# A change to a kernel

A Trainium2 kernel in raw Bass. Each change is traced through the code before it is run; then its result is given, and at the end why.

## The inputs

From the reference program:

~~~python
D_MODEL = 1024
BATCH = 1
SEQ = 512
DEPTH = 1
DEC_BATCH = 8
DEC_SEQ = 1
PAST_LEN = 4096
PAGE_SIZE = 128
MIX_WIDTH = D_MODEL
POOL_WIDTH = MIX_WIDTH // 2
POOL_GROUPS = 4
POOL_GROUP_DIM = POOL_WIDTH // POOL_GROUPS
POOL_WINDOWS = (2, 4, 8, 16)
POOL_BUF = max(POOL_WINDOWS) - 1
MLSTM_WIDTH = MIX_WIDTH - POOL_WIDTH
MLSTM_HEADS = 4
MLSTM_HEAD_DIM = MLSTM_WIDTH // MLSTM_HEADS
MLSTM_CHUNK = 64
N_MEM = 256
CA_HEADS = 4
CA_HEAD_DIM = D_MODEL // CA_HEADS
N_GROUPS = 4
EXPERTS_PER_GROUP = 4
N_EXPERTS = N_GROUPS * EXPERTS_PER_GROUP
TOP_K = 2
D_EXPERT = D_MODEL // 4
ALPHA = (2 * DEPTH) ** 0.25
BETA = (8 * DEPTH) ** -0.25
LN_EPS = 1e-5
GATE_OFF = POOL_WIDTH + 4 * MLSTM_WIDTH
IN_COLS = GATE_OFF + 2 * MLSTM_HEADS
kernel_name = "hymba_pool_mlstm_memxattn_hmoe_step"
F32 = jnp.float32
~~~

The reference program's inputs, by name, type and shape:

~~~text
x_prompt: float32 [1, 512, 1024]
x_sample: float32 [8, 1, 1024]
mem_prompt: float32 [1, 256, 1024]
cache_pool: float32 [1, 8, 15, 512]
state_mlstm_C: float32 [1, 8, 4, 128, 128]
state_mlstm_n: float32 [1, 8, 4, 128]
state_mlstm_m: float32 [1, 8, 4]
cache_mem_k: float32 [1, 8, 256, 4, 256]
cache_mem_v: float32 [1, 8, 256, 4, 256]
emb_ln_g: float32 [1024]
emb_ln_b: float32 [1024]
w_in: float32 [1, 1024, 2568]
b_i: float32 [1, 4]
b_f: float32 [1, 4]
pool_w: float32 [1, 4, 128, 128]
pool_scale: float32 [1, 512]
mlstm_norm_g: float32 [1, 512]
w_out: float32 [1, 1024, 1024]
ln1_g: float32 [1, 1024]
ln1_b: float32 [1, 1024]
ca_wq: float32 [1, 1024, 1024]
ca_wk: float32 [1, 1024, 1024]
ca_wv: float32 [1, 1024, 1024]
ca_wo: float32 [1, 1024, 1024]
ln2_g: float32 [1, 1024]
ln2_b: float32 [1, 1024]
w_gr: float32 [1, 1024, 4]
b_gr: float32 [1, 4]
w_er: float32 [1, 1024, 16]
b_er: float32 [1, 16]
w_gate: float32 [1, 16, 1024, 256]
w_up: float32 [1, 16, 1024, 256]
w_down: float32 [1, 16, 256, 1024]
ln3_g: float32 [1, 1024]
ln3_b: float32 [1, 1024]
~~~

## The kernel

This version passes the check below. Parts that the changes do not touch are left out, as marked.

~~~python
import numpy as np
import concourse.bass as bass
from concourse import mybir
from contextlib import ExitStack
F32 = mybir.dt.float32
BF16 = mybir.dt.bfloat16
U32 = mybir.dt.uint32
I32 = mybir.dt.int32
ALU = mybir.AluOpType
ACT = mybir.ActivationFunctionType
AX = mybir.AxisListType.X
D = 1024
NP_, NS = 512, 8
NTOK = NP_ + NS
TR = 128
NT = 5
SAMPLES = 3
# ... lines 18 to 21 left out
KC = D // 128
# ... lines 23 to 27 left out
NE, NG, EG = 16, 4, 4
DE = 256
C = 128
NCH = -(-NTOK // C)
R = NCH * C
# ... lines 33 to 54 left out
LW = 3
# ... lines 56 to 59 left out
COLS = 396 + 128
# ... lines 61 to 63 left out
BIG = -3.0e38
NOROW = 4095
def rows_of(t):
    return NS if t == SAMPLES else TR
# ... lines 68 to 84 left out
        for n, lane, count, rank in PASS[p]:
# ... lines 86 to 96 left out
def layer_kernel(nc, a, o):
    (o_xp, o_xs, o_ppool, o_pC, o_pn, o_pm, o_pmk, o_pmv, o_spool, o_sC, o_sn, o_sm) = o
    ctx = ExitStack()
    with ctx:
        def sb(name, shape, dt=F32):
            return ctx.enter_context(nc.sbuf_tensor(name, shape, dt))
        def sem(name):
            return ctx.enter_context(nc.semaphore(name))
# ... lines 105 to 111 left out
        lst_d = dram("lst_d", [NE * R, LW], U32)
# ... lines 113 to 118 left out
        con = sb("con", [128, COLS])
# ... lines 120 to 142 left out
        ps = [ctx.enter_context(nc.psum_tensor(f"ps{i}", [128, 512], F32)) for i in range(8)]
        RING_A, RING_D, MBANK = ps[0:3], ps[3:6], ps[6:8]
        ident = con[:, 0:128]
        invc = con[:, 256:320].rearrange("p (g c) -> p g c", g=4)
        def view(lo, n, pat=None, **kw):
# ... lines 148 to 160 left out
        earlier = lambda b: BUF[:b].count(BUF[b])
# ... lines 162 to 167 left out
        memn = view(16878, 2048, "p (m d) -> p m d", m=2)
# ... lines 169 to 183 left out
        xturn = view(9376, NT * D, "p (t k q) -> p t k q", t=NT, k=KC)
        xg = view(6304, 3072, "p (s d) -> p s d", s=3)
        picks = view(6304, NT * C, "p (t c) -> p t c", t=NT)
        slots16 = con[:, 396:396 + C]
# ... lines 188 to 213 left out
        rt = smp[0:TR, 0:NT * 100].rearrange("p (t c) -> p t c", t=NT)
        lgT = smp[:, 512:512 + 2 * TR].rearrange("p (b c) -> p b c", b=2)
        Mb16 = sb("Mb16", [TR, NT, NE], BF16)
        dst = sb("dst", [TR, 2, NT], U32)
        tokg = smp[0:TR, 1024:1024 + 2 * LW * NT].rearrange("p (t k w) -> p t k w", t=NT, k=2)
        lists = smp[0:C, 1056:1056 + LW * NE].rearrange("p (e w) -> p e w", w=LW)
        list1 = smp[0:C, 1106:1106 + LW]
        flag = sb("flag", [1, 1], I32)
        turn = smp[0:1, 1001:1005]
        part3 = smp[:, 0:2 * NT].rearrange("p (t q) -> p t q", t=NT)
        mean3, square3 = smp[:, 16:16 + NT], smp[:, 24:24 + NT]
        sortc = smp[:, 2304:2304 + SORTC]
        lists2 = smp[:, 2400:2400 + LW * KCOL].rearrange("p (n w) -> p n w", w=LW)
        idx2 = smp[:, 2446:2446 + KCOL].bitcast(U32)
        chosen = smp[0:1, 2462:2462 + NSORT].bitcast(I32)
        eps = sb("eps", [128, 1])
        act_full, act_free, dve_full, dve_free = sem("act_full"), sem("act_free"), sem("dve_full"), sem("dve_free")
# ... lines 231 to 237 stand in the diff
        x3_centred, x3_scaled, last_ready, x_out, half_out = [sem(s) for s in ("x3_centred", "x3_scaled", "last_ready", "x_out", "half_out")]
        var_ready, rstd_ready = sem("var_ready"), sem("rstd_ready")
        out_done, beta_out = sem("out_done"), sem("beta_out")
        mk_out, mv_out, mask_out = sem("mk_out"), sem("mv_out"), sem("mask_out")
# ... lines 242 to 260 left out
        rt_act, rt_dve = sem("rt_act"), sem("rt_dve")
        mask_ready, dst_ready, lst_zero, lst_out, idx_in = [sem(s) for s in ("mask_ready", "dst_ready", "lst_zero", "lst_out", "idx_in")]
# ... lines 263 to 271 left out
        sortc_in, chosen_ready, idx2_ready, pick_known = [sem(s) for s in ("sortc_in", "chosen_ready", "idx2_ready", "pick_known")]
# ... lines 273 to 276 left out
        x3_in = [sem(f"x3_in{t}") for t in range(NT)]
# ... lines 278 to 314 left out
        def _(pe):
            na, nd = [0], [0]
            def bank_a():
                k = na[0]
                na[0] += 1
                if k >= 3:
                    pe.wait_ge(act_free, k - 2)
                return RING_A[k % 3]
            def bank_d():
                k = nd[0]
                nd[0] += 1
                if k >= 3:
                    pe.wait_ge(dve_free, k - 2)
                return RING_D[k % 3]
            mm = nc.tensor.matmul
# ... lines 330 to 333 left out
            def contract(out, lhs, rhs, n=KC):
                for k in range(n):
                    last = mm(out, lhs(k), rhs(k), start=(k == 0), stop=(k == n - 1))
                return last
            def project(name, cts, src=xT, groups=GRP):
                w = use_block(name)
                for ct in cts:
                    for c0, cn in groups:
                        bk = bank_a()
                        last = contract(bk[:, 0:cn], lambda k: w[:, k, ct * 128:ct * 128 + 128],
# ... lines 344 to 361 stand in the diff
                        else:
                            use_block(name)
                    last = mm(bk[:, :], memT[:, k, m * 128:m * 128 + 128], w[:, k, :], start=(k == 0), stop=(k == KC - 1))
                last.then_inc(act_full, 1)
                used[BI[name]] = (act_full, na[0])
                at["memory", name, m] = na[0]
            def transpose_cache():
                pe.wait_ge(cache_in, 16)
                bk = bank_d()
                n = NS * NPOOL
                for g in range(4):
                    last = nc.tensor.transpose(bk[:, g * n:g * n + n], cache[:, g * 128:g * 128 + 128], ident[0:n, 0:n])
                last.then_inc(dve_full, 1)
            def transpose_keys(m):
                pe.wait_ge(act_free, at["memory", "wk1", m])
                for q in range(2):
                    bk = bank_a()
                    for k in range(4):
                        last = nc.tensor.transpose(bk[:, k * 128:k * 128 + 128], mkn[:, m, (4 * q + k) * 128:(4 * q + k + 1) * 128], ident)
                    last.then_inc(act_full, 1)
            def transpose_x(t, ready, nth=None):
                pe.wait_ge(ready, t + 1 if nth is None else nth + 1)
                n = rows_of(t)
                for q in range(2):
                    bk = bank_a()
                    for k in range(4):
# ... lines 388 to 397 stand in the diff
            transpose_keys(0)
            memory_block("wv0", 1)
            transpose_keys(1)
            transpose_x(0, x0_ready)
            memory_block("wv1", 0)
            for t in (1, 2, 3):
                transpose_x(t, x0_ready)
            memory_block("wv1", 1)
            transpose_cache()
# ... lines 407 to 412 stand in the diff
                    for g in range(4):
                        k = 2 * g + j
                        last = mm(bk[32 * g:32 * g + 32, 0:cn], wg[:, 8 * k:8 * k + 32], xT[:, k, c0:c0 + cn], start=(j == 0), stop=(j == 1))
                last.then_inc(act_full, 1)
            gate_parts = na[0]
            project("q", range(1))
            pe.wait_ge(act_free, gate_parts)
            for c0, cn in GRP:
                bk = bank_a()
                mm(bk[0:36, 0:cn], con[:, 340:376], parts[:, c0:c0 + cn], start=True, stop=True).then_inc(act_full, 1)
            project("q", range(1, 4))
            project("k", range(4))
            qk_groups = na[0]
            w = use_block("v")
            for t in range(NQT):
                bk = bank_d()
                contract(bk[:, :], lambda k: xT[:, k, t * TR:t * TR + TR], lambda k: w[:, k, :]).then_inc(dve_full, 1)
            bk = bank_d()
            for k in range(KC):
                for h in range(H):
                    last = mm(bk[32 * h:32 * h + NS, 0:HD], xT[:, k, NP_:NTOK], w[:, k, h * HD:h * HD + HD], start=(k == 0), stop=(k == KC - 1))
# ... lines 434 to 443 left out
            nc.tensor.transpose(bk[0:NS, 44:48], frow[:, NP_:NTOK], ident[0:4, 0:4]).then_inc(dve_full, 1)
# ... lines 445 to 459 left out
            def scores(h):
                for t in range(NQT):
                    bk = bank_d()
                    mm(bk[:, 0:NP_ - t * TR], kT[:, h, t * TR:t * TR + TR], qT[:, h, t * TR:NP_], start=True, stop=True).then_inc(dve_full, 1)
# ... lines 464 to 528 left out
            for i, g in enumerate((2, 3, 1, 0)):
                pe.wait_ge(dif_done, i + 1)
                for c0, cn in GRP:
                    bk = bank_a()
                    mm(bk[:, 0:cn], poolw[:, g, :], uT[:, g, PADC + c0:PADC + c0 + cn], start=True, stop=True).then_inc(act_full, 1)
# ... lines 534 to 556 left out
            banks = []
            for name in WO:
                banks.append(bank_d())
                w = use_block(name)
                for k in (4, 5, 6, 2, 3, 1, 0):
                    if k == 2:
                        pe.wait_ge(act_free, na[0])
# ... lines 564 to 567 left out
            for name, bk in zip(WO, banks):
                w = wring[:, BI[name] % WR]
                mm(bk[0:TR, :], mixT[:, KC - 1, 0:TR], w[:, KC - 1, :], start=False, stop=True).then_inc(dve_full, 1)
# ... lines 571 to 591 left out
            pe.wait_ge(act_free, at["x2 rows", 2])
# ... lines 593 to 596 left out
            pe.wait_ge(act_free, na[0])
            project("wq0", range(4), groups=GRP[1:2])
            project("wq1", range(4), groups=GRP[1:2])
            pe.wait_ge(act_free, na[0])
# ... lines 601 to 607 left out
            pe.wait_ge(act_free, na[0])
# ... lines 609 to 669 left out
            def transpose_context():
                pe.wait_ge(ctx_copied, 1)
                bk = bank_a()
                for ec in range(2):
                    last = nc.tensor.transpose(bk[:, ec * 256:ec * 256 + 128], ctxs[:, ec * 128:ec * 128 + 128], ident)
                last.then_inc(act_full, 1)
                at["sample context"] = na[0]
            def router(t):
                n = rows_of(t)
                bk = bank_a()
                for j in range(2):
                    for g in range(4):
                        k = 2 * g + j
                        last = mm(bk[32 * g:32 * g + 32, 0:n], wr[:, 20 * k:20 * k + 32], xT[:, k, START[t]:START[t] + n], start=(j == 0), stop=(j == 1))
                last.then_inc(act_full, 1)
                at["router", t] = na[0]
            def router_rows(t, bk=None):
                n = rows_of(t)
                pe.wait_ge(act_free, at["router", t])
                bk = bk or bank_d()
                mm(bk[0:n, 0:20], lgT[:, t % 2, 0:n], con[:, 376:396], start=True, stop=True).then_inc(dve_full, 1)
                at.setdefault(("router rows", t), nd[0])
# ... lines 692 to 699 stand in the diff
                                  start=(i == 0), stop=(i == min(t, NT - 1)))
# ... lines 701 to 715 stand in the diff
            pe.wait_ge(act_free, contexts_early)
            WC = ("wc0", "wc1")
            rows_project(0, WC, ctxT)
            transpose_sample_scores()
            rows_project(1, WC[0:1], ctxT)
            transpose_sample_probs()
            transpose_x(0, x2_ready)
            rows_project(1, WC[1:2], ctxT, lambda: sample_context((0, 1, 2)))
            pe.wait_ge(act_free, at["x2 rows", 0])
# ... lines 725 to 728 left out
            transpose_x(1, x2_ready)
            sample_context((3, 4, 5))
            pe.wait_ge(act_free, at["x2 rows", 1])
            router(1)
            logits_bank = bank_d()
            at["router rows", 1] = nd[0]
# ... lines 735 to 738 left out
            count_choices(0)
            transpose_context()
            def samples_between():
                pe.wait_ge(act_free, at["sample context"])
                rows_samples(WC, ctxT)
            rows_project(4, WC[0:1], ctxT, samples_between)
# ... lines 745 to 771 stand in the diff
            def turn_rows(p):
                if p > 1:
                    pe.wait_ge(xgT_act, p)
                    pe.wait_ge(xgT_dve, p - 1)
                pe.wait_ge(xg_in[p % 3], 16 * -(-p // 3))
                for q in range(2):
                    for j in range(4):
                        kk = 4 * q + j
                        last = nc.tensor.transpose(ps[q][:, j * C:j * C + C], xg[:, p % 3, kk * 128:kk * 128 + 128], ident)
                    last.then_inc(xgT_full, 1)
            def columns(p):
                if len(PASS[p]) == 1:
                    return [(PASS[p][0][0] % WS, 0, C)]
# ... lines 785 to 849 left out
            for i, t in enumerate(LAST_NORM[1:]):
                pe.wait_ge(x3_in[t], 16)
                for q in range(2):
                    for c in range(2):
                        last = mm(ps[2 * i + q][:, :], ident, y_rows[:, t, c, q * 512:q * 512 + 512], start=(c == 0), stop=(c == 1))
                    last.then_inc(sum_full, 1)
        @block.sync
        def _(sp):
# ... lines 858 to 867 left out
                sp.dma_start(kvr[:, n % 3], kv_src[n].rearrange("(m p) h e -> p m (h e)", p=128)).then_inc(kv_in[n % 3], 16)
            def gate_up_load(e, n):
                s = n % WS
                sp.dma_start(gu[s][:, 0], one_expert(gate_w, e)).then_inc(gu_in[s], 16)
# ... lines 872 to 881 stand in the diff
                sp.dma_start(xn[:, t, :], xp[START[t]:START[t] + TR, :]).then_inc(x_in, 16)
            sp.dma_start(xn[0:NS, SAMPLES, :], a["x_sample"][:, 0, :]).then_inc(x_in, 16)
            sp.dma_start(gb[:, 0, :], a["emb_ln_g"].partition_broadcast(128)).then_inc(emb_in, 16)
            sp.dma_start(gb[:, 1, :], a["emb_ln_b"].partition_broadcast(128)).then_inc(emb_in, 16)
            block_load(2)
            sp.dma_start(cache, a["cache_pool"][0].rearrange("b r c -> (b r) c")).then_inc(cache_in, 16)
# ... lines 888 to 937 left out
            with sp.If(over > 0):
                sp.wait_ge(gu_full, NPASS)
                sp.wait_ge(lst_out, 16 * 2 * NT)
# ... lines 941 to 943 left out
                with sp.Fori(0, NE) as e:
# ... lines 945 to 948 left out
                    for c in range(NCH):
# ... lines 950 to 953 left out
                        sp.dma_start(list1.bitcast(U32).unsqueeze(1), lst_e[c * C:c * C + C, bass.ds(e, 1), :]).then_inc(ov_idx, 16)
                sp.wait_ge(ov_go, NE * NCH + 1)
# ... lines 956 to 960 left out
            sp.dma_start(o_xs.rearrange("b one d -> (b one) d"), y_rows[0:NS, SAMPLES, 0, :]).then_inc(x_out, 16)
# ... lines 962 to 977 left out
        def _(act):
            nf = [0]
            steps = [0]
            A = nc.scalar.activation
            def full():
                k = nf[0]
                nf[0] += 1
                act.wait_ge(act_full, k + 1)
                return RING_A[k % 3]
            def link(ins):
# ... lines 988 to 997 stand in the diff
                A(dstn[:, m, hf * 512:hf * 512 + 512], bk[:, :], ACT.Copy).then_inc(act_free, 1)
                act.wait_ge(act_free, nf[0])
                out = (o_pmk if name == "k" else o_pmv)[0, 0].rearrange("(m p) h e -> p m (h e)", p=128)
                act.dma_start(out[:, m, hf * 512:hf * 512 + 512], dstn[:, m, hf * 512:hf * 512 + 512]).then_inc(mk_out if name == "k" else mv_out, 16)
            def take_keys(m):
                for q in range(2):
                    bk = full()
                    A(mkT[:, 4 * q:4 * q + 4, m * 128:m * 128 + 128], bk[:, :].rearrange("p (k c) -> p k c", k=4), ACT.Copy).then_inc(act_free, 1)
            def take_x(t):
                n = rows_of(t)
                for q in range(2):
                    bk = full()
# ... lines 1010 to 1033 left out
            act.wait_ge(small_in, 16 * 13)
# ... lines 1035 to 1038 left out
            act.wait_ge(act_free, nf[0])
# ... lines 1040 to 1044 left out
            A(trow[:, 0:NP_], trow[:, 0:NP_], ACT.Exp, scale=-1.0).then_inc(rows_act, 1)
# ... lines 1046 to 1064 left out
            def take_og(cts):
                for ct in cts:
                    for c0, cn in GRP:
                        bk = full()
                        A(sgT[:, ct, c0:c0 + cn], bk[:, 0:cn], ACT.Exp, scale=-1.0).then_inc(act_free, 1)
            def finish_og(cts):
                act.wait_ge(act_free, nf[0])
                x = sgT[:, cts[0]:cts[1] + 1, :]
                link(A(x, x, ACT.Ln, bias=1.0))
                A(x, x, ACT.Exp, scale=-1.0).then_inc(sig_done, 1)
# ... lines 1075 to 1077 left out
            A(sg8[:, 20:24], sg8[:, 8:12], ACT.Exp, scale=-1.0).then_inc(sgate_exp, 1)
# ... lines 1079 to 1128 left out
            for n in range(NQ):
                bk = full()
                act.wait_ge(nmax_done, n + 1)
                A(Er[:, n % 4, :], bk[:, 0:NM], ACT.Exp, bias=mx4[:, n % 4:n % 4 + 1], accum_out=mx4[:, 4 + n % 4:5 + n % 4]).then_inc(act_free, 1)
# ... lines 1133 to 1141 left out
            A(Es, RING_D[(at["sample scores"] - 1) % 3][0:32, 0:NM], ACT.Exp, bias=mx4[0:32, 0:1], accum_out=mx4[0:32, 4:5]).then_inc(s_exp, 1)
            def take_router(t):
                n = rows_of(t)
                bk = full()
                if t >= 2:
                    act.wait_ge(dve_full, at["router rows", t - 2])
                A(lgT[:, t % 2, 0:n], bk[:, 0:n], ACT.Identity, bias=colv[:, 10:11]).then_inc(act_free, 1)
            def route_exp(n):
                r = rt[0:rows_of(n), n, :]
                act.wait_ge(rt_dve, 2 * n + 1)
                A(r[:, 20:24], r[:, 20:24], ACT.Exp, accum_out=r[:, 92:93]).then_inc(rt_act, 1)
                act.wait_ge(rt_dve, 2 * n + 2)
                A(r[:, 93:94], r[:, 93:94], ACT.Exp).then_inc(rt_act, 1)
# ... lines 1155 to 1161 left out
            def turn_x(t):
                n = rows_of(t)
                act.wait_ge(x2_ready, t + 1)
                A(xturn[0:n, t], xn[0:n, t, :].rearrange("p (q k) -> p k q", k=KC), ACT.Copy).then_inc(x2_turned, 1)
                act.wait_ge(x2_turned, t + 1)
                act.dma_start(x2_d[START[t]:START[t] + n, :], xturn[0:n, t].rearrange("p k q -> p (k q)")).then_inc(x2_out, 16)
# ... lines 1168 to 1174 left out
            route_exp(0)
# ... lines 1176 to 1178 left out
            route_exp(1)
            take_sample_context()
            take_sample_rows(cross_rows)
            at["cross rows"] = nf[0]
# ... lines 1183 to 1185 left out
            take_x(SAMPLES)
            route_exp(2)
            take_router(SAMPLES)
            turn_x(SAMPLES)
# ... lines 1190 to 1197 stand in the diff
                A(xgT[:, p % 3, 0:4, :], ps[0][:, :].rearrange("p (k c) -> p k c", k=4), ACT.Copy).then_inc(xgT_act, 1)
            def expert_exp(p):
                act.wait_ge(gu_full, p + 1)
                if p > 0:
                    act.wait_ge(hh_ready, p)
                A(sgm, GU[p % 2][:, 0:DE], ACT.Exp, scale=-1.0).then_inc(sgm_ready, 1)
            def expert_hidden(p):
                act.wait_ge(hT_full, p + 1)
                A(hT[:, p % 2], HT[p % 2][:, 0:2 * C].rearrange("p (f c) -> p f c", f=2), ACT.Copy).then_inc(hT_ready, 1)
            def expert_out(p):
# ... lines 1208 to 1211 left out
                A(ysb[:, p % 3, 0:512], ps[4][:, :], ACT.Copy, scale=entry(p)[:, 1:2]).then_inc(y_act, 1)
            act.wait_ge(x2_out, 16 * NT)
            for q in range(2):
                act.wait_ge(xgT_full, q + 1)
                last = A(xgT[:, 0, 4 * q:4 * q + 4, :], ps[6 + q][:, :].rearrange("p (k c) -> p k c", k=4), ACT.Copy)
# ... lines 1217 to 1233 left out
            with act.If(over > 0):
                act.wait_ge(y_full, NPASS)
                with act.Fori(0, NE * NCH) as n:
                    act.wait_ge(ov_pe, n * 4 + MULTIPLIED)
                    A(sgm, GU[0][:, 0:DE], ACT.Exp, scale=-1.0).then_inc(ov_sg, 1)
# ... lines 1239 to 1244 left out
            for i, t in enumerate(LAST_NORM):
# ... lines 1246 to 1248 left out
                A(squares[0:n, :], xn[0:n, t, :], ACT.Square, bias=mean3[0:n, t:t + 1], accum_out=square3[0:n, t:t + 1]).then_inc(x3_square, 1)
# ... lines 1250 to 1259 left out
        def _(dve):
            V = nc.vector
            nf = [0]
            steps = [0]
            def full():
                k = nf[0]
                nf[0] += 1
                dve.wait_ge(dve_full, k + 1)
                return RING_D[k % 3]
            def link(ins):
                steps[0] += 1
                ins.then_inc(dve_step, 1)
                dve.wait_ge(dve_step, steps[0])
# ... lines 1273 to 1297 left out
            dve.wait_ge(x_in, 80)
# ... lines 1299 to 1307 left out
            dve.wait_ge(con_in, 16)
# ... lines 1309 to 1335 left out
            dve.wait_ge(dve_free, nf[0])
# ... lines 1337 to 1340 left out
            V.tensor_tensor(sg8[:, 16:20], sg8[:, 24:28], sg8[:, 8:12], ALU.subtract).then_inc(sgate_dif, 1)
# ... lines 1342 to 1356 left out
            dve.wait_ge(dve_free, nf[0])
# ... lines 1358 to 1416 left out
            def pool_diff(g):
# ... lines 1418 to 1430 left out
                V.scalar_tensor_tensor(us, csum[:, g, :], 1.0 / w, us, ALU.mult, ALU.subtract).then_inc(dif_done, 1)
# ... lines 1432 to 1463 left out
            def take_logits(t):
                bk = full()
                n = rows_of(t)
                V.tensor_copy(rt[0:n, t, 0:20], bk[0:n, 0:20]).then_inc(dve_free, 1)
            def residual(t, signal, between=(), meanwhile=None):
                for q in range(2):
                    if q == 1:
                        for step in between:
                            step()
                    bk = full()
                    x = xn[:, t, q * 512:q * 512 + 512]
                    V.scalar_tensor_tensor(x, x, ALPHA, bk[:, :], ALU.mult, ALU.add).then_inc(dve_free, 1)
                    dve.wait_ge(dve_free, nf[0])
                    if q == 0:
                        statistics(t, 0)
                norm(t, signal, first_known=True, meanwhile=meanwhile)
            def residual_samples(rows, signal):
                dve.wait_ge(act_free, at[rows])
                x = xn[0:NS, SAMPLES, :]
                link(V.scalar_tensor_tensor(x, x, ALPHA, mixed_rows if rows == "mixed rows" else cross_rows, ALU.mult, ALU.add))
                norm(SAMPLES, signal)
            dve.wait_ge(gb_in, 32)
# ... lines 1486 to 1492 left out
            dve.wait_ge(dve_free, nf[0])
# ... lines 1494 to 1514 left out
            def finish_probs(n):
                dve.wait_ge(act_free, at["attend", n])
                s = n % 4
                V.reciprocal(mx4[:, 8 + s:9 + s], mx4[:, 4 + s:5 + s]).then_inc(inv_done, 1)
            def sample_scores(b):
                dve.wait_ge(kq_done, b + 1)
                V.tensor_reduce(sS[:, :, 4 * b:4 * b + 4], kvr[:, b % 3].rearrange("p m (h e) -> p m h e", h=4), AX, ALU.add).then_inc(k_used, 1)
# ... lines 1522 to 1532 left out
            for n in range(NQ):
                k = at["attend", n] - 1
                dve.wait_ge(act_full, k + 1)
                V.tensor_reduce(mx4[:, n % 4:n % 4 + 1], RING_A[k % 3][:, 0:NM], AX, ALU.max, negate=True).then_inc(nmax_done, 1)
# ... lines 1537 to 1547 left out
            def sample_softmax():
                bk = full()
                assert nf[0] == at["sample scores"]
                V.tensor_reduce(mx4[0:32, 0:1], bk[0:32, 0:NM], AX, ALU.max, negate=True).then_inc(s_nmax, 1)
                dve.wait_ge(s_exp, 1)
                V.reciprocal(mx4[0:32, 8:9], mx4[0:32, 4:5]).then_inc(dve_free, 1)
                dve.wait_ge(dve_free, nf[0])
# ... lines 1555 to 1562 left out
            def routing(n):
                rows = rows_of(n)
# ... lines 1565 to 1567 left out
            def choose(n):
                rows, r, one = routing(n)
                gmax, m1, m2, acc, first = one["gmax"], one["m1"], one["m2"], one["acc"], one["first"]
                g, e16, gx, og, o1, o2, ein = [r[:, lo:hi] for lo, hi in ((0, 4), (4, 20), (20, 24), (24, 28), (28, 32), (32, 36), (36, 40))]
                O1, O2, tmp = [r[:, lo:lo + 16].rearrange("p (g j) -> p g j", g=NG) for lo in (40, 56, 72)]
                group = og.unsqueeze(2).broadcast_to([rows, NG, EG])
                by_expert = lambda x: x.unsqueeze(1).broadcast_to([rows, NG, EG])
                rank = con[0:rows, 336:340]
                link(V.tensor_reduce(gmax, g, AX, ALU.max))
                V.tensor_scalar(gx, g, gmax, None, ALU.subtract).then_inc(rt_dve, 1)
# ... lines 1578 to 1585 left out
                link(V.scalar_tensor_tensor(ein, o1, BIG, ein, ALU.mult, ALU.add))
                link(V.tensor_reduce(m2, ein, AX, ALU.max))
                V.tensor_scalar(one["xx"], m2, m1, None, ALU.subtract).then_inc(rt_dve, 1)
                link(V.scalar_tensor_tensor(o2, ein, m2, rank, ALU.is_equal, ALU.mult))
                link(V.tensor_reduce(first, o2, AX, ALU.max))
                link(V.tensor_scalar(o2, o2, first, None, ALU.is_equal))
                V.scalar_tensor_tensor(O1, group, acc, by_expert(o1), ALU.is_equal, ALU.mult)
                link(V.scalar_tensor_tensor(O2, group, acc, by_expert(o2), ALU.is_equal, ALU.mult))
                V.tensor_tensor(Mb16[0:rows, n, :], r[:, 40:56], r[:, 56:72], ALU.add).then_inc(mask_ready, 1)
            def gates(n):
                rows, r, one = routing(n)
                pg, xx = one["pg"], one["xx"]
                g1, g2 = [tokg[0:rows, n, k, 1:2] for k in range(2)]
                dve.wait_ge(rt_act, 2 * n + 2)
                link(V.scalar_tensor_tensor(pg, xx, 1.0, pg, ALU.add, ALU.mult))
                link(V.reciprocal(g1, pg))
                link(V.tensor_tensor(g2, g1, xx, ALU.mult))
            total = sort[:, 0:NE]
            def list_rows(n):
                rows, r, one = routing(n)
# ... lines 1606 to 1618 stand in the diff
                V.tensor_copy(dst[0:rows, :, n], r[:, 89:91]).then_inc(dst_ready, 1)
            dve.wait_ge(gb_in, 64)
            def choose_now(n):
                dve.wait_ge(dve_free, nf[0])
                choose(n)
            def list_now(n):
                gates(n)
                list_rows(n)
            residual(0, x2_ready)
            sample_softmax()
# ... lines 1629 to 1643 stand in the diff
                ncol = KCOL + NSORT
                hit = sort[:, 304:304 + NE * ncol].rearrange("p (c e) -> p c e", e=NE)
                names = sort[:, 752:752 + NE * ncol].rearrange("p (c e) -> p c e", e=NE)
                kcol, row0 = sortc[:, 0:ncol], sortc[:, ncol:ncol + KCOL]
                room, mask = sortc[:, ncol + KCOL:ncol + KCOL + NSORT], sortc[:, ncol + KCOL + NSORT:SORTC]
                expert = con[:, 320:336]
                by_rank = lambda x: x.unsqueeze(1).broadcast_to([128, NE, NE])
                by_column = lambda x, n: x.unsqueeze(1).broadcast_to([128, n, NE])
                picked, many = sort[:, 1200:1200 + ncol], sort[:, 1232:1232 + NE]
                link(V.scalar_tensor_tensor(key, total, float(NE), expert, ALU.mult, ALU.add))
                link(V.tensor_tensor(key, key, mask, ALU.mult))
                link(V.tensor_tensor(above, by_rank(key), key.unsqueeze(2).broadcast_to([128, NE, NE]), ALU.is_gt))
                link(V.tensor_reduce(rank, above, AX, ALU.add))
                link(V.tensor_tensor(hit, by_column(rank, ncol), kcol.unsqueeze(2).broadcast_to([128, ncol, NE]), ALU.is_equal))
                link(V.tensor_tensor(names[:, :, :], hit, by_column(expert, ncol), ALU.mult))
                link(V.tensor_reduce(picked, names, AX, ALU.add))
# ... lines 1660 to 1662 left out
                link(V.tensor_tensor(counted, hit[:, KCOL:ncol], by_column(total, NSORT), ALU.mult))
# ... lines 1664 to 1667 left out
                V.tensor_copy(flag[0:1, 0:1], rank[0:1, 0:1]).then_inc(flag_ready, 1)
            sort_experts()
            GU = ps[2:4]
            def expert_in(p):
                dve.wait_ge(xgT_full, 2 * p + 2)
                V.tensor_copy(xgT[:, p % 3, 4:8, :], ps[1][:, :].rearrange("p (k c) -> p k c", k=4)).then_inc(xgT_dve, 1)
            def expert_hidden(p):
# ... lines 1675 to 1679 left out
                V.reciprocal(sgm, sgm).then_inc(hsteps, 1)
# ... lines 1681 to 1684 left out
            def expert_out(p):
# ... lines 1686 to 1689 left out
                V.tensor_scalar(ysb[:, p % 3, 512:D], ps[5][:, :], entry(p)[:, 1:2], None, ALU.mult).then_inc(y_dve, 1)
# ... lines 1691 to 1698 left out
            with dve.If(over > 0):
                for i in range(3):
                    dve.wait_ge(y_out[i], 16 * (NPASS // 3))
                with dve.Fori(0, NE * NCH) as n:
                    dve.wait_ge(ov_pe, n * 4 + TURNED)
                    V.tensor_copy(xgT[:, 0, 0:4, :], ps[0][:, :].rearrange("p (k c) -> p k c", k=4)).then_inc(ovs, 1)
                    V.tensor_copy(xgT[:, 0, 4:8, :], ps[1][:, :].rearrange("p (k c) -> p k c", k=4)).then_inc(ov_dve, 1)
# ... lines 1706 to 1708 left out
                    V.reciprocal(sgm, sgm).then_inc(ovs, 1)
# ... lines 1710 to 1714 left out
                    V.tensor_copy(hT[:, 0], ps[6][:, 0:2 * C].rearrange("p (f c) -> p f c", f=2)).then_inc(ov_dve, 1)
                    dve.wait_ge(ov_pe, n * 4 + DONE)
                    V.tensor_scalar(ysb[:, 0, 0:512], ps[4][:, :], list1[:, 1:2], None, ALU.mult).then_inc(ovs, 1)
                    V.tensor_scalar(ysb[:, 0, 512:D], ps[5][:, :], list1[:, 1:2], None, ALU.mult).then_inc(ov_dve, 1)
                    dve.wait_ge(ov_out, n * 16 + 16)
            dve.wait_ge(gb_in, 96)
            dve.wait_ge(xa_ready, NT)
            for i, t in enumerate(LAST_NORM):
# ... lines 1723 to 1728 left out
                for q in range(2):
                    lo, hi = q * 512, q * 512 + 512
# ... lines 1731 to 1735 left out
                    V.tensor_tensor_reduce(out=x[:, lo:hi], in0=x[:, lo:hi], in1=total_q, scale=1.0, scalar=0.0,
                                           op0=ALU.add, op1=ALU.add, accum_out=part3[0:n, t, q:q + 1]).then_inc(row_parts, 1)
# ... lines 1738 to 1742 left out
                V.reciprocal(r, r).then_inc(x3_rstd, 1)
                if i in (0, NT - 1):
                    dve.wait_ge(x3_centred, i + 1)
                    dve.wait_ge(x3_rstd, i + 1)
                    for lo, hi in ((0, D),) if i == 0 else ((0, 512), (512, D)):
                        V.scalar_tensor_tensor(centred[:, lo:hi], centred[:, lo:hi], r, gb[0:n, 1, lo:hi], ALU.mult, ALU.add).then_inc(last_ready, 1)
        @block.gpsimd
        def _(pool):
            G = nc.gpsimd
            steps = [0]
            def link(ins):
                steps[0] += 1
                ins.then_inc(pool_step, 1)
                pool.wait_ge(pool_step, steps[0])
# ... lines 1757 to 1762 left out
            col = lambda ap: ap.rearrange("(c one) -> c one", one=1)
            pool.dma_start(colv[0:4, 8:9], col(a["b_i"][0])).then_inc(small_in, 16)
            pool.dma_start(colv[32:36, 9:10], col(a["b_f"][0])).then_inc(small_in, 16)
            pool.dma_start(colv[0:4, 10:11], col(a["b_gr"][0])).then_inc(small_in, 16)
            pool.dma_start(colv[4:20, 10:11], col(a["b_er"][0])).then_inc(small_in, 16)
            for g in range(4):
                pool.dma_start(colv[:, g:g + 1], col(a["pool_scale"][0, g * 128:g * 128 + 128])).then_inc(small_in, 16)
                pool.dma_start(colv[:, 4 + g:5 + g], col(a["mlstm_norm_g"][0, g * 128:g * 128 + 128])).then_inc(small_in, 16)
# ... lines 1771 to 1787 left out
            pool.dma_start(poolw[:, :, :], a["pool_w"][0].rearrange("g c e -> c g e")).then_inc(small_in, 16)
# ... lines 1789 to 1794 left out
            for w in (0, 2):
                G.iota(tokz[:, :, :, w].bitcast(I32), pattern=[[0, R // 128], [0, NE]], base=NOROW, channel_multiplier=0).then_inc(memset_done, 1)
# ... lines 1797 to 1871 left out
            def norm_vectors(gname, bname):
                pool.dma_start(gb[:, 0, :], a[gname][0].partition_broadcast(128)).then_inc(gb_in, 16)
                pool.dma_start(gb[:, 1, :], a[bname][0].partition_broadcast(128)).then_inc(gb_in, 16)
# ... lines 1875 to 1888 left out
            pool.wait_ge(x1_ready, NT)
# ... lines 1890 to 1893 left out
            pool.dma_start(sortc, a["consts"][:, SORT0:SORT0 + SORTC]).then_inc(sortc_in, 16)
            pool.dma_start(sq2_d, qs2).then_inc(sq2_out, 16)
            for b in range(NS):
# ... lines 1897 to 1899 left out
                G.tensor_tensor(x, x, qb[:, b % 4:b % 4 + 1].broadcast_to([128, 2, D]), ALU.mult).then_inc(kq_done, 1)
# ... lines 1901 to 1903 left out
            for w, second in ((0, 0), (2, NTOK)):
                G.iota(tokg[:, 0:SAMPLES, :, w].bitcast(I32), pattern=[[TR, SAMPLES], [second, 2]], base=0, channel_multiplier=1).then_inc(tok_ready, 1)
                for t in (SAMPLES, 4):
                    G.iota(tokg[:, t, :, w].bitcast(I32), pattern=[[second, 2]], base=START[t], channel_multiplier=1).then_inc(tok_ready, 1)
            pool.wait_ge(tok_ready, 6)
            def scatter_lists(n):
                pool.wait_ge(dst_ready, n + 1)
                m = rows_of(n)
                for k in range(2):
                    pool.indirect_dma_start(out=lst_d, out_offset=bass.IndirectOffsetOnAxis(ap=dst[0:m, k, n:n + 1], axis=0),
                                            in_=tokg[0:m, n, k, :].bitcast(U32), in_offset=None).then_inc(lst_out, 16)
            for t in range(3):
# ... lines 1916 to 1924 stand in the diff
            def list_load(p):
                i = p - NFULL
                pool.indirect_dma_start(out=lists2[:, i, :].bitcast(U32), out_offset=None, in_=lst_d,
                                        in_offset=bass.IndirectOffsetOnAxis(ap=idx2[:, i:i + 1], axis=0)).then_inc(lists_in[p % 3], 16)
# ... lines 1929 to 1940 left out
            pool.wait_ge(x2_out, 16 * NT)
# ... lines 1942 to 1995 left out
~~~

## The check

Each version is built for the chip and then run in the instruction-level simulator with its race detector on. The run must end, and the outputs must be finite and agree with the reference within bounds. A version can fail by a data race, a semaphore race, a deadlock, NaN or inf, wrong values, a read of memory that it has not written, or a refusal by the build. The simulator fills memory that was never written with NaN and refuses most reads of bytes that still belong to an earlier tile. The race detector takes semaphore waits and drains, with what follows from them, as order. Queue order serves between TensorE's matmuls and transposes, except in the row-tile case below; on another engine it does not order a compute instruction's write after an earlier compute instruction's read, whatever the distance. It also counts as data races, when nothing orders them, two engines on one PSUM bank and 32-partition quadrant, reads included; two matmuls from different row tiles of one tiling mode into one bank and quadrant; and two Pool instructions in which different Q7 cores both read or both write the same 16 partitions, the cores being counted from each operand's start partition. A wait on an engine's compute instruction covers its earlier compute instructions. Most reads of SBUF or PSUM bytes last written under another tensor's name are refused, padding included.

## Change 1, to the kernel above

~~~diff
--- before.py
+++ after.py
@@ -231,7 +231,7 @@
         dve_step, act_step, pool_step = sem("dve_step"), sem("act_step"), sem("pool_step")
         mem_in = [sem(f"mem_in{m}") for m in range(2)]
         wk_in = [sem(f"wk_in{q}") for q in range(3)]
-        con_in, x_in, gb_in, small_in, cache_in = [sem(s) for s in ("con_in", "x_in", "gb_in", "small_in", "cache_in")]
+        ident_in, con_in, x_in, gb_in, small_in, cache_in = [sem(s) for s in ("ident_in", "con_in", "x_in", "gb_in", "small_in", "cache_in")]
         wgr_in, st_in, emb_in = sem("wgr_in"), sem("st_in"), sem("emb_in")
         blk_in = [sem(f"blk_in{i}") for i in range(WR)]
         x0_ready, x1_ready, x2_ready, rows_out = sem("x0_ready"), sem("x1_ready"), sem("x2_ready"), sem("rows_out")
@@ -344,18 +344,19 @@
                                         lambda k: src[:, k, c0:c0 + cn])
                         last.then_inc(act_full, 1)
                 used[BI[name]] = (act_full, na[0])
-            pe.wait_ge(con_in, 16)
-            for m in range(2):
+            pe.wait_ge(ident_in, 16)
+            def turn_memory(m, banks):
                 pe.wait_ge(mem_in[m], 16)
                 for q in range(2):
-                    bk = bank_a() if q == 0 else bank_d()
                     for k in range(4):
-                        last = nc.tensor.transpose(bk[:, k * 128:k * 128 + 128], memn[:, m, (4 * q + k) * 128:(4 * q + k + 1) * 128], ident)
+                        last = nc.tensor.transpose(banks[q][:, k * 128:k * 128 + 128], memn[:, m, (4 * q + k) * 128:(4 * q + k + 1) * 128], ident)
                     last.then_inc(act_full if q == 0 else dve_full, 1)
-            def memory_block(name, m):
+            def memory_block(name, m, between=None):
                 w = wring[:, 0] if name == "wk0" else use_block(name)
                 bk = bank_a()
                 for k in range(KC):
+                    if k == 5 and between:
+                        between()
                     if name == "wk0" and m == 0 and k % 2 == 0:
                         if k < 6:
                             pe.wait_ge(wk_in[k // 2], 16)
@@ -388,10 +389,14 @@
                         last = nc.tensor.transpose(bk[:, k * n:k * n + n], xn[0:n, t, (4 * q + k) * 128:(4 * q + k + 1) * 128], ident[0:n, 0:n])
                     last.then_inc(act_full, 1)
                 at["x2 rows", t] = na[0]
-            for m in range(2):
-                pe.wait_ge(act_free, m + 1)
-                pe.wait_ge(dve_free, m + 1)
-                memory_block("wk0", m)
+            turn_memory(0, (bank_a(), bank_d()))
+            second = (bank_a(), bank_d())
+            pe.wait_ge(act_free, 1)
+            pe.wait_ge(dve_free, 1)
+            memory_block("wk0", 0, lambda: turn_memory(1, second))
+            pe.wait_ge(act_free, 2)
+            pe.wait_ge(dve_free, 2)
+            memory_block("wk0", 1)
             for m in range(2):
                 memory_block("wk1", m)
             memory_block("wv0", 0)
@@ -407,6 +412,7 @@
             transpose_x(4, x0_ready)
             pe.wait_ge(act_free, na[0])
             pe.wait_ge(wgr_in, 48)
+            pe.wait_ge(con_in, 16)
             for c0, cn in GRP:
                 bk = bank_a()
                 for j in range(2):
@@ -692,8 +698,8 @@
             def count_choices(n):
                 pe.wait_ge(mask_ready, n + 1)
                 bk = bank_d()
-                for t in range(n, n + (2 if n == NT - 1 else 1)):
-                    m = rows_of(min(t, NT - 1))
+                for t in range(n, NT + 1 if n == SAMPLES else n + 1):
+                    m = TR
                     for i in range(min(t + 1, NT)):
                         ni = rows_of(i)
                         last = mm(bk[0:m, t * NE:t * NE + NE], (trib if i == t else onesb)[0:ni, 0:m], Mb16[0:ni, i, :],
@@ -701,15 +707,18 @@
                 last.then_inc(dve_full, 1)
             def pick_rows(t):
                 n = rows_of(t)
-                pe.wait_ge(dst_ready, t + 1)
+                pe.wait_ge(pick_known, {0: 1, 1: 2, 2: 3, 4: 4, SAMPLES: 5}[t])
                 pe.wait_ge(x2_turned, t + 1)
                 for q in range(2):
                     if t == 0:
                         mm(ps[6 + q][:, :], ident, con[:, 128:129].broadcast_to([128, 512]), start=True, stop=False)
                     for j in range(4):
-                        last = mm(ps[6 + q][:, j * C:j * C + C], xturn[0:n, t, 4 * q + j, :], picks[0:n, t, :], start=False, stop=(t == NT - 1 and j == 3))
-                    if t == NT - 1:
+                        last = mm(ps[6 + q][:, j * C:j * C + C], xturn[0:n, t, 4 * q + j, :], picks[0:n, t, :], start=False, stop=(t == SAMPLES and j == 3))
+                    if t == SAMPLES:
                         last.then_inc(xgT_full, 1)
+            def spare():
+                pe.wait_ge(act_free, na[0] - 2)
+                return RING_A[na[0] % 3]
             def keep_running(bank, n):
                 for _ in range(n):
                     mm(bank[:, 0:336], ident, con[:, 0:336], start=True, stop=True)
@@ -745,27 +754,30 @@
             transpose_x(2, x2_ready)
             pe.wait_ge(act_free, at["x2 rows", 2])
             router(2)
-            count_choices(1)
             router_rows(2)
             rows_project(4, WC[1:2], ctxT, lambda: transpose_x(SAMPLES, x2_ready))
             for name in WC:
                 used[BI[name]] = (dve_full, nd[0])
             pe.wait_ge(act_free, na[0])
             router(SAMPLES)
+            count_choices(1)
+            pick_rows(0)
             router_rows(SAMPLES)
             count_choices(2)
-            pick_rows(0)
-            pick_rows(1)
+            keep_running(spare(), 2)
             transpose_x(4, x2_ready)
+            keep_running(spare(), 2)
             pe.wait_ge(act_free, na[0])
             router(4)
+            keep_running(spare(), 1)
             router_rows(4)
+            pick_rows(1)
             pick_rows(2)
-            count_choices(3)
-            keep_running(RING_A[na[0] % 3], 5)
-            count_choices(4)
-            pick_rows(3)
+            keep_running(spare(), 4)
+            count_choices(SAMPLES)
+            keep_running(spare(), 3)
             pick_rows(4)
+            pick_rows(SAMPLES)
             pe.wait_ge(dve_free, nd[0])
             pe.wait_ge(act_free, na[0])
             GU, YB, HT = ps[2:4], ps[4:6], ps[6:8]
@@ -872,10 +884,12 @@
                 sp.dma_start(gu[s][:, 1], one_expert(up_w, e)).then_inc(gu_in[s], 16)
             def down_load(e, n):
                 sp.dma_start(dn[n % WS], one_expert(down_w, e)).then_inc(dn_in[n % WS], 16)
-            for m in range(2):
+            def memory_load(m):
                 sp.dma_start(memn[:, m, :], a["mem_prompt"][0, m * 128:m * 128 + 128, :]).then_inc(mem_in[m], 16)
+            memory_load(0)
             for q in range(4):
                 sp.dma_start(wring[:, 0, 2 * q:2 * q + 2, :], BLOCKS[0][1][:, 2 * q:2 * q + 2, :]).then_inc(wk_in[q] if q < 3 else blk_in[0], 16)
+            memory_load(1)
             block_load(1)
             xp = a["x_prompt"][0]
             for t in PROMPT:
@@ -988,10 +1002,11 @@
                 steps[0] += 1
                 ins.then_inc(act_step, 1)
                 act.wait_ge(act_step, steps[0])
-            act.dma_start(con[:, :], a["consts"][:, 0:COLS]).then_inc(con_in, 16)
+            act.dma_start(ident, a["consts"][:, 0:128]).then_inc(ident_in, 16)
             for m in range(2):
                 bk = full()
                 A(memT[:, 0:4, m * 128:m * 128 + 128], bk[:, :].rearrange("p (k c) -> p k c", k=4), ACT.Copy).then_inc(act_free, 1)
+            act.dma_start(con[:, 128:COLS], a["consts"][:, 128:COLS]).then_inc(con_in, 16)
             def take_memory(name, hf, m):
                 dstn = mkn if name == "k" else mv
                 bk = full()
@@ -1190,8 +1205,12 @@
             take_x(4)
             take_router(4)
             turn_x(4)
-            route_exp(3)
-            route_exp(4)
+            act.wait_ge(rt_dve, 2 * SAMPLES + 1)
+            for t in (SAMPLES, 4):
+                last = A(rt[:, t, 20:24], rt[:, t, 20:24], ACT.Exp, accum_out=rt[:, t, 92:93])
+            last.then_inc(rt_act, 1)
+            act.wait_ge(rt_dve, 2 * SAMPLES + 2)
+            A(rt[:, SAMPLES:NT, 93:94], rt[:, SAMPLES:NT, 93:94], ACT.Exp).then_inc(rt_act, 1)
             GU, HT = ps[2:4], ps[6:8]
             def expert_in(p):
                 act.wait_ge(xgT_full, 2 * p + 1)
@@ -1606,13 +1625,10 @@
                 bk = full()
                 tmp = r[:, 72:88]
                 last = V.scalar_tensor_tensor(tmp, bk[0:rows, n * NE:(n + 1) * NE], float(NE), con[0:rows, 320:336], ALU.mult, ALU.add)
-                if n == NT - 1:
-                    last = V.tensor_copy(total, bk[:, NT * NE:(NT + 1) * NE])
                 last.then_inc(dve_free, 1)
-                V.tensor_tensor(r[:, 95:96], r[:, 40:41], r[:, 56:57], ALU.add).then_inc(pick_known, 1)
+                link(V.tensor_tensor(r[:, 95:96], r[:, 40:41], r[:, 56:57], ALU.add))
                 dve.wait_ge(dve_free, nf[0])
-                dve.wait_ge(pick_known, n + 1)
-                V.tensor_scalar(picks[0:rows, n, :], slots16[0:rows, :], tmp[:, 0:1], r[:, 95:96], ALU.is_equal, ALU.mult)
+                V.tensor_scalar(picks[0:rows, n, :], slots16[0:rows, :], tmp[:, 0:1], r[:, 95:96], ALU.is_equal, ALU.mult).then_inc(pick_known, 1)
                 both = r[:, 40:72].rearrange("p (k e) -> p k e", k=2)
                 link(V.tensor_tensor(both, both, tmp.unsqueeze(1).broadcast_to([rows, 2, NE]), ALU.mult))
                 link(V.tensor_reduce(r[:, 89:91], both, AX, ALU.add))
@@ -1629,15 +1645,70 @@
             residual(1, x2_ready, between=(take_sample_probs,))
             residual(2, x2_ready, between=(lambda: take_logits(0), lambda: choose_now(0), lambda: take_logits(1), lambda: choose_now(1)))
             list_now(0)
-            residual(4, x2_ready, between=(lambda: residual_samples("cross rows", x2_ready), lambda: list_now(1),
-                                           lambda: take_logits(2), lambda: choose_now(2)), meanwhile=lambda: gates(2))
+            V.memset(rt[:, SAMPLES, :], 0.0)
+            residual(4, x2_ready, between=(lambda: residual_samples("cross rows", x2_ready), lambda: take_logits(2), lambda: choose_now(2)),
+                     meanwhile=lambda: gates(1))
             take_logits(SAMPLES)
-            list_rows(2)
-            choose_now(SAMPLES)
+            list_rows(1)
+            list_now(2)
             take_logits(4)
-            choose_now(4)
-            list_now(SAMPLES)
-            list_now(4)
+            dve.wait_ge(dve_free, nf[0])
+            def choose_last():
+                r = rt[:, SAMPLES:NT, :]
+                col = lambda i: r[:, :, i]
+                wide = lambda i: r[:, :, i:i + 1].broadcast_to([TR, 2, EG])
+                gmax, m1, acc, xx, first = 88, 89, 91, 93, 94
+                g, gx, og, o1, o2, ein = [r[:, :, lo:hi] for lo, hi in ((0, 4), (20, 24), (24, 28), (28, 32), (32, 36), (36, 40))]
+                e16, O1, O2, tmp = [r[:, :, lo:lo + 16].rearrange("p t (g j) -> p t g j", g=NG) for lo in (4, 40, 56, 72)]
+                group = og.unsqueeze(3).broadcast_to([TR, 2, NG, EG])
+                by_expert = lambda x: x.unsqueeze(2).broadcast_to([TR, 2, NG, EG])
+                rank = con[:, 336:340].unsqueeze(1).broadcast_to([TR, 2, EG])
+                link(V.tensor_reduce(col(gmax), g, AX, ALU.max))
+                V.tensor_tensor(gx, g, wide(gmax), ALU.subtract).then_inc(rt_dve, 1)
+                dve.wait_ge(rt_dve, 2 * SAMPLES + 1)
+                link(V.scalar_tensor_tensor(og, gx, 0.0, rank, ALU.is_equal, ALU.mult))
+                link(V.tensor_reduce(col(acc), og, AX, ALU.max))
+                link(V.tensor_tensor(og, og, wide(acc), ALU.is_equal))
+                link(V.tensor_tensor(tmp, group, e16, ALU.mult))
+                link(V.tensor_reduce(ein, tmp.rearrange("p t g j -> p t j g"), AX, ALU.add))
+                link(V.tensor_reduce(col(m1), ein, AX, ALU.max))
+                link(V.tensor_tensor(ein, ein, wide(m1), ALU.subtract))
+                link(V.scalar_tensor_tensor(o1, ein, 0.0, rank, ALU.is_equal, ALU.mult))
+                link(V.tensor_reduce(col(first), o1, AX, ALU.max))
+                link(V.tensor_tensor(o1, o1, wide(first), ALU.is_equal))
+                link(V.scalar_tensor_tensor(ein, o1, BIG, ein, ALU.mult, ALU.add))
+                link(V.tensor_reduce(col(acc), ein, AX, ALU.max))
+                V.tensor_copy(col(xx), col(acc)).then_inc(rt_dve, 1)
+                link(V.tensor_tensor(o2, ein, wide(acc), ALU.is_equal))
+                link(V.tensor_tensor(o2, o2, rank, ALU.mult))
+                link(V.tensor_reduce(col(first), o2, AX, ALU.max))
+                link(V.tensor_tensor(o2, o2, wide(first), ALU.is_equal))
+                V.tensor_tensor(O1, group, by_expert(o1), ALU.mult)
+                link(V.tensor_tensor(O2, group, by_expert(o2), ALU.mult))
+                V.tensor_tensor(Mb16[:, SAMPLES:NT, :], r[:, :, 40:56], r[:, :, 56:72], ALU.add).then_inc(mask_ready, 1)
+            def list_last():
+                r = rt[:, SAMPLES:NT, :]
+                pg, xx = r[:, :, 92:93], r[:, :, 93:94]
+                g1, g2 = [tokg[:, SAMPLES:NT, k, 1:2] for k in range(2)]
+                tmp = r[:, :, 72:88]
+                dve.wait_ge(rt_act, 2 * SAMPLES + 2)
+                link(V.scalar_tensor_tensor(pg, xx, 1.0, pg, ALU.add, ALU.mult))
+                link(V.reciprocal(g1, pg))
+                V.tensor_tensor(g2, g1, xx, ALU.mult)
+                link(V.tensor_tensor(r[:, :, 95:96], r[:, :, 40:41], r[:, :, 56:57], ALU.add))
+                bk = full()
+                link(V.scalar_tensor_tensor(tmp, bk[:, SAMPLES * NE:NT * NE].rearrange("p (t e) -> p t e", t=2), float(NE),
+                                            con[:, 320:336].unsqueeze(1).broadcast_to([TR, 2, NE]), ALU.mult, ALU.add))
+                V.tensor_scalar(picks[:, 4, :], slots16, tmp[:, 1, 0:1], r[:, 1, 95:96], ALU.is_equal, ALU.mult).then_inc(pick_known, 1)
+                V.tensor_scalar(picks[0:NS, SAMPLES, :], slots16[0:NS, :], tmp[0:NS, 0, 0:1], r[0:NS, 0, 95:96], ALU.is_equal, ALU.mult).then_inc(pick_known, 1)
+                V.tensor_copy(total, bk[:, NT * NE:(NT + 1) * NE]).then_inc(dve_free, 1)
+                dve.wait_ge(dve_free, nf[0])
+                both = r[:, :, 40:72].rearrange("p t (k e) -> p t k e", k=2)
+                link(V.tensor_tensor(both, both, tmp.unsqueeze(2).broadcast_to([TR, 2, 2, NE]), ALU.mult))
+                link(V.tensor_reduce(r[:, :, 89:91], both, AX, ALU.add))
+                V.tensor_copy(dst[:, :, SAMPLES:NT], r[:, :, 89:91].rearrange("p t k -> p k t")).then_inc(dst_ready, 2)
+            choose_last()
+            list_last()
             def sort_experts():
                 dve.wait_ge(sortc_in, 16)
                 key, above, rank = sort[:, 16:32], sort[:, 32:288].rearrange("p (e f) -> p e f", f=NE), sort[:, 288:304]
@@ -1916,9 +1987,8 @@
                 norm_rstd(t)
             scatter_lists(0)
             norm_rstd(SAMPLES)
-            scatter_lists(1)
             norm_rstd(4)
-            for n in range(2, NT):
+            for n in range(1, NT):
                 scatter_lists(n)
             pool.wait_ge(lst_out, 16 * 2 * NT)
             pool.dma_start(lists.bitcast(U32), lst_e[0:C, :, :]).then_inc(idx_in, 16)
~~~

### Trace

1. Hunks in order.
 - Semaphores: `ident_in` is added.
 - PE start: `turn_memory(m, banks)` replaces the memory loop, and `memory_block` gains `between`, fired at `k == 5`.
 - `wk0` order: second transposes run inside the first block, with waits `act_free`/`dve_free` 1 then 2.
 - `pe.wait_ge(con_in, 16)` moves to before the gate matmuls.
 - `count_choices`: m becomes `TR`; n=SAMPLES covers t=3, 4, 5.
 - `pick_rows`: waits on `pick_known`; the last tile is SAMPLES. `spare()` is new.
 - PE routing order: `count_choices(1)` now follows `router(SAMPLES)`, with `keep_running` calls between.
 - SP: memory load 1 goes after the wk0 loads.
 - ACT: `con` loads in two pieces; `route_exp(3)` and `(4)` become joint activations.
 - DVE: `list_rows` signals `pick_known` from `picks`; tiles 3 and 4 go to `choose_last`/`list_last`; `rt[:, SAMPLES, :]` is zeroed.
 - Pool: scatter 1 moves behind `norm_rstd(4)`.

2. Start-up rings. `turn_memory(0, ...)` takes A-bank 0 and D-bank 0; `second` takes A1 and D1; `wk0` m=0 takes A2. `act_full` rises to 1 (memory 0), 2 (memory 1, inside k=5) and 3 (block). ACT's `full()` meets them in that order: two memT copies, then the block. `wk0` m=1 takes A0 after `act_free` 1. Does the middle-of-group transpose disturb A2's accumulation? It writes A1 and D1, other banks, so no bits of A2 are cleared. The SP loads that PE needs are all issued without a PE wait in the printed lines. No cycle appears.

3. Split constants. `ident` is columns 0:128, waited for by `ident_in`. The remaining columns are `con[:, 128:COLS]`, whose first PE reader printed is the gate part (`con[:, 340:376]`), after `pe.wait_ge(con_in, 16)`. The printed DVE wait is `dve.wait_ge(con_in, 16)`; whether DVE reads `ident` lies in left-out lines. Printed DVE uses begin at column 320.

4. `spare()`. With na banks taken, the next is `RING_A[na % 3]`, last used as ordinal na-3, whose release is `act_free` na-2. That is the wait given, so no ACT read overlaps `keep_running`. Its writes are followed in PE order by later groups with start=True.

5. Ring D order after tile 4's first half. Does the DVE take banks as PE fills them? PE: `rows_project(4, WC[0:1], ...)`, `router_rows(2)`, `rows_project(4, WC[1:2], ...)`, then `count_choices(1)` = ordinal K, `router_rows(SAMPLES)` = K+1, `count_choices(2)` = K+2, `router_rows(4)` = K+3, `count_choices(SAMPLES)` = K+4. DVE: `residual(4)` takes WC0, `take_logits(2)`, WC1; then `take_logits(SAMPLES)` = K, `list_rows(1)` = K+1, `list_now(2)` = K+2, `take_logits(4)` = K+3, `list_last` = K+4. Ordinals K and K+1 are crossed.

6. Effect of the crossing. `take_logits(SAMPLES)` copies `bk[0:8, 0:20]` of the count bank: columns 16:32 hold counts and 0:16 older contents. `list_rows(1)` reads `bk[0:128, 16:32]` of the router bank, of which only rows 0:8, columns 0:20 are newly written. `full()` waits only on the count `dve_full`, so neither a race nor a hang arises from this. The sample logits and tile 1's `tmp`, `picks` and `dst` are wrong. `dst` feeds `scatter_lists(1)`; a large stale value cast to uint32 could even leave `lst_d`, but the size of the stale data cannot be formed from the printed lines.

7. `rt_dve` and `rt_act` counts. `choose` 0, 1, 2 give `rt_dve` 6; `choose_last` gives 7 at gx and 8 at xx. ACT waits 7 and 8. `rt_act` after three `route_exp` is 6, then 7 and 8; `list_last` waits 8. Counts agree.

8. Buffer `gx` = `rt[:, 3:5, 20:24]`. DVE: `V.tensor_tensor(gx, g, wide(gmax), ALU.subtract).then_inc(rt_dve, 1)`, own wait for 7, then `link(V.scalar_tensor_tensor(og, gx, 0.0, rank, ALU.is_equal, ALU.mult))` reads gx. ACT: `act.wait_ge(rt_dve, 2 * SAMPLES + 1)` passes on that same increment, then `A(rt[:, t, 20:24], rt[:, t, 20:24], ACT.Exp, ...)` overwrites gx in place. Is there a wait that holds ACT until the og read is finished? The only later signal is 8, and ACT waits for it after both Exps. Nor does DVE's read wait for anything from ACT other than 7. The Trainium skill's overview states that engines run in parallel and synchronise only through semaphores. So the DVE read and the ACT write of the same bytes are unordered: a data race. If ACT wins, a maximum's 0 becomes 1 and the comparison with 0.0 fails.

9. The rest of `choose_last`. `xx` is copied from `acc` and signalled; `acc` is not rewritten afterwards. ACT's later Exp rewrites column 93 only, which DVE next touches after `rt_act` 8. Operands have at most three free dimensions. Rows 8 to 127 of tile 3 come from `memset`; their values stay finite (gx=0, xx=0). Many linked steps stand between the memset and `choose_last`. What else used those columns of `smp` is in left-out lines.

10. `count_choices(SAMPLES)` waits `mask_ready` 4: three `choose` plus one. t=3 and t=4 write rows 0:128 of columns 48:80 and t=5 columns 80:96, exactly what `list_last` reads. `pick_known` reaches 1, 2, 3 in `list_rows`, then 4 for tile 4 and 5 for SAMPLES, as the `pick_rows` map asks. `dst_ready` goes 3 to 5, and scatter 3 and 4 wait 4 and 5. These close.

11. Weighing. Two faults stand: the crossed D-ring banks (wrong values, possibly a bad scatter index), and the unordered DVE read of `gx` against ACT's in-place Exp. The race follows from synchronisation alone, whatever the data, and is what the detector reports before outputs are compared. The crossing comes earlier in time but stops the run only if an index leaves its range. The forecast is a data race on `rt[:, 3:5, 20:24]`.

Verdict before the run: it fails with a data race (chance of passing: 3 in 100).

### Result

The version failed with a data race.

~~~text
RaceCondition: Single-core race (core 0)
WRITE(lst_d) without proper synchronization with prior op WRITE(lst_d) that updates lst_out to 32, but this WRITE only waited on lst_out >= 0. Both are SDMA packets (numbered per (queue, engine) ring, over the whole run, in the order their producers registered them): prior is packet #74 on SWDGE queue 0 (qPoolDynamic) engine 1; current is packet #75 on SWDGE queue 0 (qPoolDynamic) engine 5: different SDMA engines of one queue, and nothing but a waited semaphore orders packets across engines. Remedy: wait the earlier DMA's semaphore before issuing the later one, or keep every packet of one dest [cut]
Prior Instruction I-5566 :  PL DMACopy out=[dt.uint32@lst_d_set:[[3, 10240], [1, 3]]] in=[dt.uint32@smp_set+1027:[[2560, 128], [1, 3]], dt.uint32@dst_set+5:[[10, 128], [1, 1]], R[Pool_last_index_5564]] queue=qPoolDynamic mode=Copy oob_is_err=True cce_op=AluOpType.bypass single_packet=False ant_dge_precooked=False  update:S[lst_out]+=16
Current Instruction I-5578 :  PL DMACopy out=[dt.uint32@lst_d_set:[[3, 10240], [1, 3]]] in=[dt.uint32@smp_set+1030:[[2560, 128], [1, 3]], dt.uint32@dst_set+1:[[10, 128], [1, 1]], R[Pool_last_index_5576]] queue=qPoolDynamic mode=Copy oob_is_err=True cce_op=AluOpType.bypass single_packet=False ant_dge_precooked=False  update:S[lst_out]+=16
~~~

## Trying a fix

Steps 5 and 6 found it: prior `smp_set+1027`, `dst_set+5` is tile 0's second choice; current `smp_set+1030`, `dst_set+1` is tile 1's first, misplaced by the crossed bank. DVE must list tile 1 before `take_logits(SAMPLES)`. Step 8's `gx` race, not reached, is mended too.

~~~diff
--- before.py
+++ after.py
@@ -1649,6 +1649,6 @@
             residual(4, x2_ready, between=(lambda: residual_samples("cross rows", x2_ready), lambda: take_logits(2), lambda: choose_now(2)),
                      meanwhile=lambda: gates(1))
+            list_rows(1)
             take_logits(SAMPLES)
-            list_rows(1)
             list_now(2)
             take_logits(4)
@@ -1665,7 +1665,7 @@
                 rank = con[:, 336:340].unsqueeze(1).broadcast_to([TR, 2, EG])
                 link(V.tensor_reduce(col(gmax), g, AX, ALU.max))
-                V.tensor_tensor(gx, g, wide(gmax), ALU.subtract).then_inc(rt_dve, 1)
+                link(V.tensor_tensor(gx, g, wide(gmax), ALU.subtract))
+                V.scalar_tensor_tensor(og, gx, 0.0, rank, ALU.is_equal, ALU.mult).then_inc(rt_dve, 1)
                 dve.wait_ge(rt_dve, 2 * SAMPLES + 1)
-                link(V.scalar_tensor_tensor(og, gx, 0.0, rank, ALU.is_equal, ALU.mult))
                 link(V.tensor_reduce(col(acc), og, AX, ALU.max))
                 link(V.tensor_tensor(og, og, wide(acc), ALU.is_equal))
~~~

DVE then takes count 1, sample logits, count 2 in PE's order, so tile 1 gets its own list slots. `rt_dve` 7 now comes from the last read of `gx`, so ACT's Exp follows it; the totals stay 7 and 8. No wait of PE depends on the swapped order. The remaining risk is a fault later in the run, for instance in the zeroed columns of `smp`, whose other uses are partly left out. Chance of passing: 77 in 100.

The patched version passed the check.

The run bears out the swap as the cure for the bank order. The edit at `gx` was not tested alone, so it is not proven, and the patched version was not run on a chip. It gives up ACT's Exp overlapping the `og` compare. "DVE must list tile 1 before `take_logits(SAMPLES)`" is too strong: PE could instead run `router_rows(SAMPLES)` before `count_choices(1)`.

## Why change 1 failed

The Trainium skill's DMA page gives the rule: nothing orders DMAs across the 16 engines except a waited completion semaphore. `scatter_lists` has no such wait between its DMAs, so only distinct list rows make them safe. Before the change, PE ran `count_choices(1)` before `router_rows(2)` and the DVE `list_now(1)` before `take_logits(2)`, which agreed. By the code a chip is harmed too: tile 1's lists and the sample logits come from the wrong bank.

The trace in hindsight. The verdict of a data race was right, but it rested on the wrong fault: step 11 ranked the `gx` race first. Step 5 found the real cause, the crossed banks, though it leans on left-out `rows_project` lines.

Step 6 is false in "neither a race nor a hang arises from this": wrong `dst` values can make two tiles' scatters meet in one row. Step 11 is false in "stops the run only if an index leaves its range": an index equal to another tile's row suffices. Its "is what the detector reports before outputs are compared", said of the `gx` race, is false as well: the report names `lst_d`, not `rt[:, 3:5, 20:24]`.

Step 8 is wrong in "other than 7": `rt_dve` 7 is DVE's own increment, so DVE's read of `gx` waits for nothing from ACT there. The `gx` race of step 8 stands by the code all the same, but no run shows it. The patched version lacks it, since `rt_dve` 7 now comes from the `og` compare that reads `gx`.

To carry over. When a change reorders the fills or the takes of a counted PSUM ring, list the producer's and consumer's sequences side by side. Where the swapped data become scatter indices, check also whether unwaited DMAs relied on those indices being distinct.
